# A change to a kernel

A Trainium2 kernel in raw Bass. Each change is traced through the code before it is run; then its result is given, and at the end why.

## The inputs

From the reference program:

~~~python
D_MODEL = 1024
BATCH = 1
SEQ = 512
DEPTH = 2
N_MIXERS = 2
N_HGRN_LAYERS = (DEPTH + 1) // 2
N_ATTN_LAYERS = DEPTH // 2
HGRN_EXPAND = 128
HGRN_HEADS = D_MODEL // HGRN_EXPAND
HGRN_KEY_DIM = HGRN_EXPAND
HGRN_VAL_DIM = D_MODEL // HGRN_HEADS
HGRN_QK_WIDTH = HGRN_HEADS * HGRN_KEY_DIM
HGRN_V_WIDTH = HGRN_HEADS * HGRN_VAL_DIM
HGRN_IN_WIDTH = 2 * HGRN_QK_WIDTH + 2 * HGRN_V_WIDTH
HGRN_CHUNK = 64
ATTN_HEAD_DIM = 128
DILATED_GROUPS = ((128, 1), (512, 4), (2048, 16))
HEADS_PER_GROUP = 4
N_GROUPS = len(DILATED_GROUPS)
ATTN_HEADS = HEADS_PER_GROUP * N_GROUPS
ATTN_WIDTH = ATTN_HEADS * ATTN_HEAD_DIM
ROPE_THETA = 10000.0
D_FF = ((8 * D_MODEL // 3 + 255) // 256) * 256
NORM_EPS = 1e-6
DEPTH_2 = 1
NSA_HEADS = 8
NSA_KV_GROUPS = 2
NSA_HPG = NSA_HEADS // NSA_KV_GROUPS
NSA_HEAD_DIM = 64
N_NSA_BRANCH = 3
CMP_LEN = 32
CMP_STRIDE = 16
CMP_HIDDEN = 128
SLC_LEN = 64
SLC_TOPK = 16
WINDOW = 512
Q_BLOCK = 128
FORCE_SCORE = 1.0e4
GLA_HEADS = 4
GLA_DK = 64
def setup_inputs(seed=0):
    out = dict(first_inputs(seed))
    for name, value in second_inputs(seed + 1).items():
        if name != "x":
            out[name + "_2"] = value
    return out
def setup_inputs(seed=0):
    import zlib
    import numpy as np
    out = dict(_drawn_inputs(seed))
    spreads = {}
    factors = {'hgrn_out_norm': 3.049,
     'norm_mix_2': 3.783,
     'cmp_pe_k_2': 8.0,
     'cmp_pe_v_2': 22.821,
     'gla_gate_b_2': 3.461,
     'gla_norm_2': 7.57,
     'norm_ffn_2': 12.243}
    for name, (base, spread) in spreads.items():
        noise = np.random.default_rng([zlib.crc32(name.encode()), seed]).standard_normal(out[name].shape)
        drawn = base * np.exp(spread * noise) if base else spread * noise
        out[name] = jnp.asarray(drawn.astype(out[name].dtype))
    for name, factor in factors.items():
        out[name] = (out[name] * factor).astype(out[name].dtype)
    return out
~~~

## The kernel

This version passes the check below. Parts that the changes do not touch are left out, as marked.

~~~python
import concourse.bass as bass
from concourse import mybir
from contextlib import ExitStack
F32 = mybir.dt.float32
R32 = mybir.dt.float32r
U32 = mybir.dt.uint32
ALU = mybir.AluOpType
ACT = mybir.ActivationFunctionType
AX = mybir.AxisListType
P = 128
T = 512
D = 1024
DC = D // P
# ... lines 14 to 16 left out
HEADS_H = 8
C = 128
NCH = T // C
LEVELS = 7
# ... lines 21 to 34 left out
SLOT = 11 * P
HC = FC // 2
ARENA = 28736
H_AT = ARENA - DC * T
SECTIONS = [
    ("hgrn", 4 * HEADS_H, 8 * P), ("hgrn_out", DC, 8 * P),
# ... lines 41 to 47 left out
WIDTH = {name: width for name, _, width in SECTIONS}
FIRST = {}
_n = 0
for _name, _units, _ in SECTIONS:
    FIRST[_name] = _n
# ... lines 53 to 57 left out
SPLIT = [(name, k) for name, units, _ in SECTIONS for k in range(units) if (name, k) not in PLAIN]
SPLIT_AT = {unit: n for n, unit in enumerate(SPLIT)}
def split_use(section, k, i=None, per=0):
    n = SPLIT_AT[(section, k)]
    done = n + 1 if i is None else i * per + (n + 1)
    if n < 2:
        return n % 2, done, None
    last, lk = SPLIT[n - 2]
    free = FIRST[last] + lk + 1
    return n % 2, done, free if i is None else i * per + free
def two_later(section, k):
    return SPLIT[SPLIT_AT[(section, k)] + 2]
def ring_use(section, k, i=None, per=0):
    n = FIRST[section] + k
    count = 16 * (n // RING + 1)
    return n % RING, count if i is None else i * (16 * per // RING) + count
def program(nc, a, out):
    names = """x_loaded norm_consts consts_loaded w_hi w_lo u_tmp u_hi u_lo_even u_lo_odd g_full g_hi g_lo o_full o_hi o_lo
        m_full m_hi m_lo spilled reloaded nsa_consts w_used h_ready sq_ready sq_sum ms_ready rstd lb_steps
        sig_f sig_q sig_g vf_ready forget key query silu_g log_f cum dec_in dec_out chunk_decay
        x_ready vt_ps vt_ready kt_ps kt_ready score_ps scores st_ps states o_ps o_sq o_ms o_rstd o_scaled
        gate_norm up_norm gate_sig gate_silu stored credit
        av_ready raw_ready rope_cos rope_sin qk_ready sc_ps sc_masked sc_negmax p_exp swapped mix_top mix_diff
        mix_exp mix_mass mix_sum mix_recip mix_weight swapped_back p_norm pt_ps pt_ready ao_ps ao_hi ao_lo
        nt_ready nrot_ps nrope_cos nrope_sin nrope ntm_ready ngate_ready gv_ready cmp_loaded kvpe_zero kvpe
# ... lines 83 to 89 stand in the diff
        s = {n: ctx.enter_context(nc.semaphore(n)) for n in names}
        w_ready = [ctx.enter_context(nc.semaphore(f"w_ready{r}")) for r in range(RING)]
        LINE = 1024
        base = (nc.sbuf_base + 31) // 32 * 32
        arena_at = (base + 511) // 512 * 512
        us_at = (arena_at + 4 * ARENA + LINE - 1) // LINE * LINE
        ctx.enter_context(nc.sbuf_tensor("below", [P, (arena_at - base) // 4], F32))
        arena = sb("arena", ARENA)
        ctx.enter_context(nc.sbuf_tensor("between", [P, (us_at - arena_at) // 4 - ARENA], F32))
        h = arena[:, H_AT:ARENA].rearrange("p (c t) -> p c t", c=DC)
        hid = nc.alloc_sbuf_tensor_at("hid", [P, 2, HC, T], R32, offset=arena_at)
        ao_split = nc.alloc_sbuf_tensor_at("ao_split", [P, 2, GROUPS * HPG, T], R32, offset=arena_at)
        us = ctx.enter_context(nc.sbuf_tensor("u_split", [P, 2, DC, T], R32))
        ws = ctx.enter_context(nc.sbuf_tensor("w_split", [P, 2, 2, SLOT], R32))
        ring = sb("ring", RING, SLOT)
        rs = sb("rs_norm", T)
        gains = sb("gains_sb", NORMS, DC)
        ident = sb("ident_sb", P)
        ones = sb("ones_sb", P)
        lvl_mask = sb("lvl_mask_sb", LEVELS, P // 2)
        reset = sb("reset_sb", T)
        small = sb("small", 16)
        hgain, ggain, eps, waited = [small[:, n:n + 1] for n in range(4)]
# ... lines 113 to 123 left out
        ps = ctx.enter_context(nc.psum_tensor("ps", [P, 8, 512], F32))
        def views(used=0):
            at = [used]
            def take(*shape):
                n = 1
                for x in shape:
                    n *= x
                v = arena[:, at[0]:at[0] + n]
                at[0] += n
                assert at[0] <= ARENA, at[0]
                if len(shape) == 2:
                    v = v.rearrange("p (a b) -> p a b", a=shape[0])
                if len(shape) == 3:
                    v = v.rearrange("p (a b c) -> p a b c", a=shape[0], b=shape[1])
                return v
            return take
        take = views(used=2 * HC * T)
        sq_, sf_, sg_ = take(T), take(T), take(T)
        vf, fg, key0, qry0, lf = take(T), take(T), take(T), take(T), take(T)
        key = [key0, arena[:, 8 * T:9 * T]]
        qry = [qry0, arena[:, 9 * T:10 * T]]
        sgl, bcum = take(T), take(T)
        dec = take(LEVELS + 2, T)
        vT = take(NCH, C)
        kT = take(NCH, C)
        sc_mat = take(T)
        st = take(NCH, P)
        chd = take(NCH)
        osq, ors, otmp = take(T), take(T), take(T)
# ... lines 153 to 158 stand in the diff
        omlb, lb = lbt[:, 6], lbt[:, 5]
        take = views()
        take(GROUPS * HPG, T)
        aV = take(GROUPS, TT * T).rearrange("p g (b n) -> p g b n", b=TT)
        scm = take(4 * T)
        PTs = take(4 * T)
        QK = [take(2 * GROUPS, T) for _ in range(2)]
        raw, tsin = take(2, T), take(2, T)
        own0, stats, e_mix = take(2, TT), take(2, GROUPS, TT), take(GROUPS, TT)
        top, z_sum, z_rec, w0 = [take(TT) for _ in range(4)]
        assert 48 * T + 60 <= H_AT
        SC = [scm[:, 0:1024].rearrange("p (b n) -> p b n", b=4), scm[:, 1024:1536].rearrange("p (b n) -> p b n", b=4),
              scm[:, 1536:2048].rearrange("p (b n) -> p b n", b=4)]
        SC_BANKS = [ps[:, 4:6].rearrange("p a (b n) -> p (a b) n", b=2), ps[:, 6].rearrange("p (b n) -> p b n", b=4),
                    ps[:, 7].rearrange("p (b n) -> p b n", b=4)]
        take = views()
        gdec = take(LEVELS + 2, T)
        gsc, gst, gosq, gors = take(T), take(NCH, P), take(T), take(T)
        gkT = take(3 * P)
        gsig, gsr = take(T), take(2, T)
        la, qg, kg = take(2, T), take(2, T), take(2, T)
        vG = take(TT, HEADS_G * P)
        gchd = take(2, NCH)
        zab, lrS = arena[:, 11 * T:13 * T].rearrange("p (a t) -> p a t", a=2), arena[:, 10 * T:11 * T]
        ngate = take(TT, 3 * HEADS_N)
        hsig, hidk, kc = take(2, 2 * NB), take(2 * NB), take(NB)
        cmx, csum, crec, cw = [take(TT, HEADS_N) for _ in range(4)]
        nmax, nneg, nsum, nrec, nw = [take(2, TT) for _ in range(5)]
        take = views(used=28 * T)
# ... lines 188 to 191 left out
        take = views(used=H_AT)
# ... lines 193 to 198 left out
        shared = arena[:, 0:5120]
# ... lines 200 to 203 left out
        take = views(used=2 * HC * T)
        msig, mtmp = take(4, T), take(2, T)
        assert 2 * HC * T + 6 * T <= 28 * T
        def tokens(g, b):
            return slice(b * P, (b + 1) * P) if g == 0 else slice(b, T, RESIDUES)
# ... lines 209 to 223 left out
        def _(sp):
# ... lines 225 to 228 left out
            for name, units, width in SECTIONS:
                w, n0 = a["w_" + name], FIRST[name]
# ... lines 231 to 238 left out
                if loops > 1:
                    with sp.Fori(0, loops) as i:
                        for k in range(k0, k0 + RING):
                            r = (n0 + k) % RING
                            sp.wait_ge(s["w_used"], i * RING + (n0 + k - RING + 1))
# ... lines 244 to 246 left out
                for k in range(k0, units):
                    r = (n0 + k) % RING
                    sp.wait_ge(s["w_used"], n0 + k - RING + 1)
# ... lines 250 to 269 left out
        def _(pe):
# ... lines 271 to 277 left out
            def unit(section, k, act, bank, i=None, per=0, n=8, ready=None, part=None):
                r, v, _ = split_use(section, k, i, per)
                lo, hi = part or (0, n)
                if lo == 0:
                    pe.wait_ge(s["w_lo"], v)
                for c in range(lo, hi):
                    if ready is not None:
                        ready(c)
                    w = slice(c * P, (c + 1) * P)
                    nc.tensor.matmul(ps[:, bank], ws[:, 0, r, w], act[:, 0, c], start=c == 0, stop=False)
                    nc.tensor.matmul(ps[:, bank], ws[:, 0, r, w], act[:, 1, c], start=False, stop=False)
                    m = nc.tensor.matmul(ps[:, bank], ws[:, 1, r, w], act[:, 0, c], start=False, stop=c == n - 1)
                return m
            THIRDS = ((0, 3), (3, 6), (6, 8))
            def used(m):
                m.then_inc(s["w_used"], 1)
# ... lines 294 to 298 left out
            def u_chunk(m):
                def ready(c):
                    pe.wait_ge(s["u_lo_odd"] if c % 2 else s["u_lo_even"], 4 * m + c // 2 + 1)
                return ready
            def project(section, k_upd, act, sem):
                def chunk(c):
                    pe.wait_ge(sem, c + 1)
                with pe.Fori(0, DC // RING) as i:
                    for j in range(RING):
                        pe.wait_ge(s["h_ready"], i * RING + (8 * k_upd + j + 1))
                        used(unit(section, j, act, j % 2, i, RING, ready=None if j else chunk))
            def ffn(f, k_upd, m):
                for half in range(2):
                    gu, down, G = f"gu{f}{'ab'[half]}", f"down{f}{'ab'[half]}", HC * (2 * f + half)
                    def tile(j, i=None, ready=None):
                        at = G + j + 1 if i is None else i * 2 + (G + j + 1)
                        pe.wait_ge(s["g_full"], at)
                        if ready is not None:
                            pe.wait_ge(s["h_ready"], h_done(k_upd - 1, DC - 2))
                        used(unit(gu, 2 * j, us, 2 * (j % 2), i, 4, ready=ready))
                        if ready is not None:
                            mean_square((1, 3, 6)[f])
                            pe.wait_ge(s["h_ready"], h_done(k_upd - 1, DC - 1))
                        used(unit(gu, 2 * j + 1, us, 2 * (j % 2) + 1, i, 4))
                    tile(0, ready=None if half else u_chunk(m))
# ... lines 324 to 330 left out
                    with pe.Fori(0, DC // 4) as i:
                        for j in range(4):
                            pe.wait_ge(s["h_ready"], i * 4 + (8 * (k_upd + half) + j + 1))
                            used(unit(down, j, hid, 4 + j % 2, i, 4, n=HC, ready=hid_chunk if j == 0 else None))
            BANK = (1, 0, 2, 3)
            FREED = ("sig_f", "query", "silu_g", "vf_ready")
            def hgrn_project(head, k, ready=None, part=None):
                name, first, *loop = hgrn_unit(head, k)
                if head != 0 and (part is None or part[0] == 0):
                    pe.wait_ge(s[FREED[k]], cnt(later(head, -1), 1, 1))
                m = unit(name, first, us, BANK[k], *loop, ready=ready, part=part)
                if part is None or part[1] == 8:
                    used(m)
            def chunk_scores(head, it, dv, k_, q_, rows, first_x=True, between=lambda n: None):
                for c in range(NCH):
                    t = slice(c * C, (c + 1) * C)
                    m = nc.tensor.matmul(ps[:, 4, t], k_[rows, t], q_[rows, t], start=True, stop=True)
                m.then_inc(s["score_ps"], 1)
                for n, levels in enumerate(LEVEL_PAIRS, 1):
# ... lines 350 to 353 left out
                    for k, l in enumerate(levels):
                        for c in range(NCH):
                            t, at = slice(c * C, (c + 1) * C), (k * NCH + c) * C // 2
# ... lines 357 to 359 left out
                    m.then_inc(s["score_ps"], 1)
                    if n < len(LEVEL_PAIRS):
                        between(n - 1)
            def chunk_states(keys, values):
                for c in range(NCH - 1):
                    m = nc.tensor.matmul(ps[:, 6, c * C:(c + 1) * C], keys(c), values(c), start=True, stop=True)
                m.then_inc(s["st_ps"], 1)
            def chunk_outputs(head, it, values, sc, stv, dv, rows):
                pe.wait_ge(s["scores"], cnt(head, 8, 8))
                pe.wait_ge(s["states"], cnt(head, 3, 3))
                pe.wait_ge(s["x_ready"], cnt(it, 9, 9))
                for c in range(NCH):
                    t = slice(c * C, (c + 1) * C)
                    m = nc.tensor.matmul(ps[:, 7, t], values(c), sc[:, t], start=True, stop=c == 0)
                    if c:
                        m = nc.tensor.matmul(ps[:, 7, t], stv[rows, c], dv[rows, L_STATE, t], start=False, stop=True)
                m.then_inc(s["o_ps"], 1)
            def output_mean_square(head, sq):
                pe.wait_ge(s["o_sq"], cnt(head, 1, 1))
                nc.tensor.matmul(ps[:, 6], ones[:], sq, start=True, stop=True).then_inc(s["o_ms"], 1)
            ALL = slice(0, P)
            LAST_HEAD = ((0, 3, 5), (0, 5, 6), (1, 0, 1))
# ... lines 382 to 390 stand in the diff
                pe.wait_ge(s["vf_ready"], cnt(head, 1, 1))
                if not last:
                    pe.wait_ge(s["o_rstd"], cnt(head, 2, 2))
                for c in range(NCH):
                    m = nc.tensor.transpose(ps[:, 3 if last else 6, c * C:(c + 1) * C], vf[:, c * C:(c + 1) * C], ident[:])
                m.then_inc(s["vt_ps"], 1)
                x = (head if isinstance(head, int) else head[1]) % 2
                pe.wait_ge(s["key"], cnt(head, 1, 1))
                pe.wait_ge(s["query"], cnt(head, 1, 1))
                more = not last
                chunk_scores(head, head, dec, key[x], qry[x], ALL,
                             between=lambda n: hgrn_project(nxt, 2, part=THIRDS[n]) if more else hgrn_out(*LAST_HEAD[n]))
                pe.wait_ge(s["vt_ready"], cnt(head, 1, 1))
                if last:
                    pe.wait_ge(s["o_rstd"], 2 * head + 2)
                pe.wait_ge(s["x_ready"], cnt(head, 9, 8))
                for c in range(NCH - 1):
                    m = nc.tensor.transpose(ps[:, 6, c * C:(c + 1) * C], dec[:, L_END, c * C:(c + 1) * C], ident[:])
                m.then_inc(s["kt_ps"], 1)
                if more:
                    hgrn_project(nxt, 3, part=(0, 4))
                else:
                    hgrn_out(0, 6, 7)
                pe.wait_ge(s["kt_ready"], cnt(head, 1, 1))
                chunk_states(lambda c: kT[:, c], lambda c: vT[:, c])
                if more:
                    hgrn_project(nxt, 3, part=(4, 8))
                else:
                    hgrn_out(1, 1, 3)
                chunk_outputs(head, head, lambda c: vT[:, c], sc_mat, st, dec, ALL)
                if not isinstance(head, int):
                    hgrn_project(nxt2, 0)
                elif more:
                    hgrn_out(0, 0, 3)
                else:
                    hgrn_out(1, 3, 5)
                output_mean_square(head, osq)
                if not isinstance(head, int):
                    hgrn_project(nxt2, 1)
                elif last:
                    hgrn_out(1, 5, 7)
            pe.wait_ge(s["norm_consts"], 32)
            mean_square(0)
            for k in range(4):
                hgrn_project(0, k, ready=None if k else u_chunk(0))
            for k in range(2):
# ... lines 437 to 447 stand in the diff
                    w = slice(cc * width, (cc + 1) * width)
                    uh, ul = us[:, 0, c0 + cc, toks], us[:, 1, c0 + cc, toks]
                    nc.tensor.matmul(o, uh, ws[:, 0, rr, w], start=first and cc == 0, stop=False)
                    nc.tensor.matmul(o, uh, ws[:, 1, rr, w], start=False, stop=False)
                    m = nc.tensor.matmul(o, ul, ws[:, 0, rr, w], start=False, stop=last and cc == per - 1)
                return m
            mean_square(2)
            for g in range(GROUPS):
                base = 4 * (g % 2)
                for n in range(4):
                    rr, v, _ = split_use("attn_v", 4 * g + n)
                    pe.wait_ge(s["w_lo"], v)
                    if g == 0:
                        u_chunk(2)(2 * n)
                        u_chunk(2)(2 * n + 1)
                    for tt in range(TT):
                        if g == 2 and n == 0:
                            pe.wait_ge(s["av_ready"], tt + 1)
                        m = by_tokens(ps[:, base + tt], rr, 2, 512, 2 * n, tokens(g, tt), n == 0, n == 3)
                    used(m)
            def qk_tile(N):
                if N >= 4:
# ... lines 470 to 472 left out
                used(unit("attn_qk", N, us, N % 4))
# ... lines 474 to 492 left out
            def attn_out(k):
                n, second = k // 8 * 4 + k % 4, k % 8 // 4
                rr, v, _ = split_use("attn_out", k)
                pe.wait_ge(s["w_lo"], v)
                rows = ps[:, n].rearrange("p (b m) -> p b m", b=TT)
                for c in range(6):
                    g, j, w = c % 3, 2 * second + c // 3, slice(c * P, (c + 1) * P)
                    oh, ol = ao_split[:, 0, g * HPG + j], ao_low(g, j)
                    nc.tensor.matmul(ps[:, n], ws[:, 0, rr, w], oh, start=not second and c == 0, stop=False)
                    nc.tensor.matmul(rows, ws[:, 0, rr, w], ol, start=False, stop=False)
                    m = nc.tensor.matmul(ps[:, n], ws[:, 1, rr, w], oh, start=False, stop=second == 1 and c == 5)
                used(m)
            def attn_core(j):
# ... lines 506 to 512 left out
                for n, g in enumerate((1, 2, 0)):
                    hd = slice(j * P, (j + 1) * P)
# ... lines 515 to 549 left out
            def fm_tile(n):
                if n >= 2:
                    pe.wait_ge(s["nt_ready"], n - 1)
                used(unit("gla_fm", n, us, n % 2, ready=None if n else u_chunk(4)))
            def token_major(section, units, per, width, base, freed=lambda tt: None, after=lambda n: None):
                for n in range(units):
                    rr, v, _ = split_use(section, n)
# ... lines 557 to 562 left out
                    used(m)
# ... lines 564 to 567 left out
            used(unit("gla_lr", 0, us, 0))
# ... lines 569 to 581 left out
            def mid(name, part=None):
                if part is None or part[0] == 0:
                    sem, v = MID_FREED[name]
                    pe.wait_ge(s[sem], v)
                m = unit("mid", MID_UNIT[name], us, MID_BANK[name], part=part)
                if part is None or part[1] == 8:
                    used(m)
# ... lines 589 to 598 left out
            def compress_hidden(x):
                pe.wait_ge(s["kvpe"], 8 * (x + 1))
                pe.wait_ge(s["nrope_sin"], x + 1)
                for half in range(2):
# ... lines 603 to 607 left out
                    used(m)
            def compress_out():
                pe.wait_ge(s["cmp_loaded"], 32)
                pe.wait_ge(s["hid"], 2)
# ... lines 612 to 617 left out
            def compressed_scores():
# ... lines 619 to 622 left out
                for tt in range(TT):
                    for hh in range(HEADS_N):
                        rows = slice(hh // 4 * HD, hh // 4 * HD + HD)
# ... lines 626 to 628 left out
            def gla_scores(hh, weave):
                p, I = hh // 2, HEADS_H + hh
                rows = slice(hh % 2 * HD, hh % 2 * HD + HD)
# ... lines 632 to 634 left out
            def gla_keys(p):
                pe.wait_ge(s["o_rstd"], 2 * (HEADS_H + 2 * p) + 2)
# ... lines 637 to 640 left out
            def gla_states(hh):
                pe.wait_ge(s["kt_ready"], HEADS_H + hh // 2 + 1)
                pe.wait_ge(s["o_rstd"], 2 * (HEADS_H + hh) + 2)
                chunk_states(lambda c: gkT[:, c * P:(c + 1) * P], lambda c: vG[:, c, hh * P:(hh + 1) * P])
            def gla_outputs(hh):
                I = HEADS_H + hh
                rows = slice(hh % 2 * HD, hh % 2 * HD + HD)
                pe.wait_ge(s["o_scaled"], I)
# ... lines 649 to 701 left out
            def nsa_scores(e):
                hh, x = divmod(e, 2)
                rows = slice(hh // 4 * HD, hh // 4 * HD + HD)
# ... lines 705 to 722 left out
            def nsa_values(e):
# ... lines 724 to 727 left out
                vcols = slice(x * P + hh // 4 * HD, x * P + hh // 4 * HD + HD)
                rows = slice(hh % 2 * HD, hh % 2 * HD + HD)
# ... lines 730 to 735 left out
            pe.wait_ge(s["o_scaled"], HEADS_H + HEADS_G)
# ... lines 737 to 746 left out
            for j in range(DC):
                b = 4 * (j % 2)
                pe.wait_ge(s["merged"], j + 1)
                if j == 1:
                    pe.wait_ge(s["oa_acc"], HEADS_N)
                used(unit("merge", 3 * j, us, b))
                used(unit("merge", 3 * j + 1, us, b + 1))
# ... lines 754 to 762 left out
                used(m)
            project("mix_out", 7, hid, s["m_lo"])
# ... lines 765 to 767 left out
        def _(act):
            def hi(section, k, i=None, per=0):
                r, v = ring_use(section, k, i, per)
                slot, _, free = split_use(section, k, i, per)
                w = WIDTH[section]
                if free is not None:
                    act.wait_ge(s["w_used"], free)
                act.wait_ge(w_ready[r], v)
                nc.scalar.copy(ws[:, 0, slot, 0:w], ring[:, r, 0:w]).then_inc(s["w_hi"], 1)
            def norm(n, nxt=None):
                m = NORM_INPUT[n]
                for c in range(DC):
                    if n == 0:
                        act.wait_ge(s["x_loaded"], 16 * 8)
                    else:
                        act.wait_ge(s["h_ready"], h_done(NORM_AFTER[n], c))
# ... lines 784 to 796 left out
            def early_norm(n, section, nxt, weights=lambda c: None):
                m = NORM_INPUT[n]
                for c in range(DC):
# ... lines 800 to 804 left out
                    act.wait_ge(s["h_ready"], h_done(NORM_AFTER[n], c))
# ... lines 806 to 818 left out
            def ffn(f, nxt):
                for half in range(2):
                    gu, down, G = f"gu{f}{'ab'[half]}", f"down{f}{'ab'[half]}", HC * (2 * f + half)
                    def tile(j, i=None):
# ... lines 823 to 833 left out
                        dst = hid[:, 0, j] if i is None else hid[:, 0, bass.ds(i * 2 + j, 1)].rearrange("p a t -> p (a t)")
# ... lines 835 to 846 left out
            def decay_exps(it, dv, part):
                lo, hi, ready = ((5, 7, 2), (3, 5, 4), (0, 3, 7), (7, 8, 8))[part]
                act.wait_ge(s["dec_in"], cnt(it, 8, ready))
# ... lines 850 to 858 left out
            def output_rstd(head, r):
                act.wait_ge(s["o_ms"], cnt(head, 1, 1))
                nc.scalar.activation(r, ps[:, 6], ACT.Ln, scale=1.0 / P, bias=eps[:, 0:1]).then_inc(s["o_rstd"], 1)
                act.wait_ge(s["o_rstd"], cnt(head, 2, 3))
                nc.scalar.activation(r, r, ACT.Exp, scale=-0.5).then_inc(s["o_rstd"], 1)
            act.wait_ge(s["credit"], 2)
            norm(0, "hgrn")
            def hgrn_sigmoid(head, k, dst, done):
                src = (1, 0, 2)[k]
                act.wait_ge(s["w_used"], cnt(head, 4, FIRST["hgrn"] + k + 1))
                if head != 0 and k:
                    act.wait_ge(s[("", "query", "silu_g")[k]], cnt(later(head, -1), 1, 1))
                nc.scalar.activation(dst, ps[:, src], ACT.Sigmoid).then_inc(s[done], 1)
# ... lines 872 to 874 left out
            def hgrn_value(head):
                act.wait_ge(s["w_used"], cnt(head, 4, FIRST["hgrn"] + 4))
# ... lines 877 to 895 left out
            def hgrn_head(head):
# ... lines 897 to 909 left out
                if more:
                    hi(*hgrn_unit(nxt2, 0)) if not isinstance(head, int) else hi("hgrn_out", 0)
# ... lines 912 to 914 left out
                    hi(*hgrn_unit(nxt2, 1)) if not isinstance(head, int) else hi("hgrn_out", 1)
# ... lines 916 to 921 left out
                output_rstd(head, ors)
                act.wait_ge(s["o_full"], cnt(head, 1, 1))
                dst = (hid[:, 0, head] if isinstance(head, int) else
                       hid[:, 0, bass.ds(head[0] * 2 + head[1], 1)].rearrange("p a t -> p (a t)"))
# ... lines 926 to 929 left out
            early_norm(1, "hgrn_out", "gu0a")
            ffn(0, "attn_v")
            norm(2, "attn_v")
            for g in range(GROUPS):
                for k in range(4 * g + 2, 4 * g + 6):
                    hi("attn_v", k) if k < 12 else hi("attn_qk", k - 12)
                for tt in range(TT):
                    act.wait_ge(s["w_used"], FIRST["attn_v"] + 4 * (g + 1))
# ... lines 938 to 940 left out
            def take_raw(N, weights=True):
                if weights:
                    qk_weights(N + 2)
                act.wait_ge(s["w_used"], FIRST["attn_qk"] + N + 1)
# ... lines 945 to 1001 left out
            def take_fm(section, k, bank, dst, scale=1.0):
                act.wait_ge(s["w_used"], FIRST[section] + k + 1)
# ... lines 1004 to 1009 left out
            act.wait_ge(s["w_used"], FIRST["gla_lr"] + 1)
# ... lines 1011 to 1021 left out
            for tt in range(TT):
                act.wait_ge(s["w_used"], FIRST["gla_v"] + 4)
# ... lines 1024 to 1034 left out
            for tt in range(TT):
                act.wait_ge(s["w_used"], FIRST["nsa_tm"] + 2)
# ... lines 1037 to 1043 left out
            def output_gate(n):
                name = f"r{n}"
                ahead("mid", MID_UNIT[name])
                act.wait_ge(s["w_used"], FIRST["mid"] + MID_UNIT[name] + 1)
# ... lines 1048 to 1053 left out
            def hidden_sigmoid(x):
                act.wait_ge(s["w_used"], FIRST["mid"] + MID_UNIT["wv1" if x else "wk1"] + 1)
# ... lines 1056 to 1086 left out
            for g in range(2):
                for k in range(4):
                    rows = slice(32 * k, 32 * k + 32)
# ... lines 1090 to 1125 left out
            for j in range(DC):
                for k in range(2):
                    hi("merge", 3 * (j + 1) + k) if j + 1 < DC else hi("mix_out", k)
                    act.wait_ge(s["w_used"], FIRST["merge"] + 3 * j + k + 1)
# ... lines 1130 to 1134 left out
                nc.scalar.copy(hid[:, 0, j], mtmp[:, j % 2]).then_inc(s["m_hi"], 1)
# ... lines 1136 to 1143 left out
        def _(pool):
            def lo(section, k, i=None, per=0):
                slot, done, _ = split_use(section, k, i, per)
                r, _ = ring_use(section, k)
                w = WIDTH[section]
                pool.wait_ge(s["w_hi"], done)
                nc.gpsimd.tensor_tensor(ws[:, 1, slot, 0:w], ring[:, r, 0:w], ws[:, 0, slot, 0:w].bitcast(F32),
# ... lines 1151 to 1172 left out
            def ffn(f):
                for half in range(2):
                    gu, down, G = f"gu{f}{'ab'[half]}", f"down{f}{'ab'[half]}", HC * (2 * f + half)
                    def tile(j, i=None):
# ... lines 1177 to 1179 left out
                        dst, src = ((hid[:, 1, j], hid[:, 0, j]) if i is None else
                                    [hid[:, x, bass.ds(i * 2 + j, 1)].rearrange("p a t -> p (a t)") for x in (1, 0)])
# ... lines 1182 to 1220 left out
            def hgrn_head(head):
# ... lines 1222 to 1225 left out
                elif head == HEADS_H - 2:
                    hgrn_decayed(nxt, {4: lambda: lo("hgrn_out", 0), 7: lambda: lo("hgrn_out", 1)})
                pool.wait_ge(s["o_hi"], cnt(head, 1, 1))
                dst, src = ((hid[:, 1, head], hid[:, 0, head]) if isinstance(head, int) else
                            [hid[:, x, bass.ds(head[0] * 2 + head[1], 1)].rearrange("p a t -> p (a t)") for x in (1, 0)])
                nc.gpsimd.tensor_tensor(dst, otmp, src.bitcast(F32), ALU.subtract).then_inc(s["o_lo"], 1)
# ... lines 1232 to 1234 left out
            early_norm(1, "hgrn_out", "gu0a")
# ... lines 1236 to 1287 left out
            for j in range(DC):
# ... lines 1289 to 1291 left out
                nc.gpsimd.tensor_tensor(hid[:, 1, j], mtmp[:, j % 2], hid[:, 0, j].bitcast(F32), ALU.subtract
# ... lines 1293 to 1296 left out
        def _(dve):
            def norm(n, done=None):
# ... lines 1299 to 1304 left out
                for c in range(DC):
                    if m is not None and c >= 4:
                        dve.wait_ge(s["u_lo_odd"] if c % 2 else s["u_lo_even"], 4 * m + (c - 4) // 2 + 1)
                    nc.vector.scalar_tensor_tensor(out=h[:, c] if m is None else utmp[:, c % 4], in0=h[:, c],
                                                   scalar=gains[:, n, c:c + 1], in1=rs[:], op0=ALU.mult, op1=ALU.mult
                                                   ).then_inc(done if m is None else s["u_tmp"], 1)
# ... lines 1311 to 1316 left out
            def add_square(n, c):
# ... lines 1318 to 1320 left out
                nc.vector.tensor_tensor(nacc, nsq[:, 0] if c == 1 else nacc, nsq[:, c % 4], ALU.add
                                        ).then_inc(s["sq_sum"], 1)
            def early_input(n, c):
                m = NORM_INPUT[n]
                if c >= 4:
                    dve.wait_ge(s["u_lo_odd"] if c % 2 else s["u_lo_even"], 4 * m + (c - 4) // 2 + 1)
                dve.wait_ge(s["h_ready"], h_done(NORM_AFTER[n], c))
                nc.vector.tensor_scalar(utmp[:, c % 4], h[:, c], gains[:, n, c:c + 1], None, ALU.mult
                                        ).then_inc(s["u_tmp"], 1)
                if c >= 2:
                    add_square(n, c - 1)
                if c % 2:
                    dve.wait_ge(s["u_hi"], 8 * m + c + 1)
                    nc.vector.tensor_tensor(us[:, 1, c], utmp[:, c % 4], us[:, 0, c].bitcast(F32), ALU.subtract
                                            ).then_inc(s["u_lo_odd"], 1)
            def residual_and_input(section, norm):
                for c in range(DC):
                    dve.wait_ge(s["w_used"], FIRST[section] + c + 1)
                    nc.vector.tensor_tensor(h[:, c], h[:, c], ps[:, c % 2], ALU.add).then_inc(s["h_ready"], 1)
                    early_input(norm, c)
            def residual(section, base, norm=None):
                loops = DC if norm is None else DC // 2
                with dve.Fori(0, loops // 2) as i:
                    for j in range(2):
                        dve.wait_ge(s["w_used"], i * 2 + (FIRST[section] + j + 1))
                        hj = h[:, bass.ds(i * 2 + j, 1)].rearrange("p a t -> p (a t)")
                        nc.vector.tensor_tensor(hj, hj, ps[:, base + j], ALU.add).then_inc(s["h_ready"], 1)
                for j in range(loops, DC):
                    dve.wait_ge(s["w_used"], FIRST[section] + j + 1)
                    nc.vector.tensor_tensor(h[:, j], h[:, j], ps[:, base + j % 2], ALU.add).then_inc(s["h_ready"], 1)
                    for c in {5: (1, 2, 3), 6: (4, 5), 7: (6,)}.get(j, ()):
                        add_square(norm, c)
            def ffn(f, norm):
                for half in range(2):
                    gu, down, G = f"gu{f}{'ab'[half]}", f"down{f}{'ab'[half]}", HC * (2 * f + half)
                    def tile(j, i=None, first=False):
# ... lines 1357 to 1360 left out
                        dve.wait_ge(s["w_used"], at(FIRST[gu] + 2 * j + 1, 4))
# ... lines 1362 to 1364 left out
                        dve.wait_ge(s["w_used"], at(FIRST[gu] + 2 * j + 2, 4))
# ... lines 1366 to 1381 left out
            nc.vector.memset(start[:, 1:2], 0.0).then_inc(s["h_ready"], 2)
            nc.vector.memset(start[:, 3:4], 0.0).then_inc(s["merged"], 2)
            nc.vector.memset(lbt[:, 7, 0:1], 0.0).then_inc(s["o_lo"], 1)
            nc.vector.memset(start[:, 2:3], 0.0).then_inc(s["o_rstd"], 2)
# ... lines 1386 to 1388 left out
            def cumulate(it, b, log_decay):
                nc.vector.tensor_tensor_scan(b, reset[:], log_decay, 0.0, ALU.mult, ALU.add).then_inc(s["cum"], 1)
# ... lines 1391 to 1408 left out
            def gather_scores(head, sc, after=lambda n: None):
                dve.wait_ge(s["score_ps"], cnt(head, 5, 1))
                nc.vector.tensor_tensor(sc.rearrange("p (c t) -> p c t", c=NCH), ps[:, 4].rearrange("p (c t) -> p c t", c=NCH),
                                        ident[:, None, :].broadcast_to((P, NCH, P)), ALU.mult).then_inc(s["scores"], 1)
                after(0)
                for n, levels in enumerate(LEVEL_PAIRS, 1):
                    dve.wait_ge(s["score_ps"], cnt(head, 5, n + 1))
                    for k, l in enumerate(levels):
                        done, mm = LEVELS - l, 1 << l
                        dve.wait_ge(s["scores"], cnt(head, 8, done))
                        pv = ps[:, 4 + n % 2, k * T // 2:(k + 1) * T // 2].rearrange("p (c b m) -> p c b m", c=NCH, m=mm)
                        sv = sc.rearrange("p (c b h m) -> p c b h m", c=NCH, h=2, m=mm)[:, :, :, 1]
                        mk = lvl_mask[:, l].rearrange("p (b m) -> p b m", m=mm)[:, None].broadcast_to((P, NCH, P // 2 // mm, mm))
                        nc.vector.memset(waited[:], 0.0)
                        nc.vector.copy_predicated(sv, mk.bitcast(U32), pv).then_inc(s["scores"], 1)
                        after(done)
            def chain_states(head, it, stv, ends):
                dve.wait_ge(s["st_ps"], cnt(head, 1, 1))
                nc.vector.tensor_copy(stv[:, 1], ps[:, 6, 0:C]).then_inc(s["states"], 1)
                for c in (1, 2):
                    dve.wait_ge(s["states"], cnt(head, 3, c))
                    dve.wait_ge(s["chunk_decay"], cnt(it, 1, 1))
                    nc.vector.scalar_tensor_tensor(out=stv[:, c + 1], in0=stv[:, c], scalar=ends[:, c:c + 1],
                                                   in1=ps[:, 6, c * C:(c + 1) * C], op0=ALU.mult, op1=ALU.add
                                                   ).then_inc(s["states"], 1)
# ... lines 1434 to 1440 stand in the diff
            norm(0)
            dve.wait_ge(s["consts_loaded"], ALL_CONSTANTS)
            lbs = s["lb_steps"]
            nc.vector.tensor_tensor(lbt[:, 3], lbl[:, 0], lbl[:, 1], ALU.max).then_inc(lbs, 1)
            dve.wait_ge(lbs, 1)
            nc.vector.tensor_tensor(lbt[:, 3], lbt[:, 3], lbl[:, 2], ALU.max).then_inc(lbs, 1)
            dve.wait_ge(lbs, 2)
            for r in range(3):
                nc.vector.tensor_tensor(lbt[:, r], lbl[:, r], lbt[:, 3], ALU.subtract).then_inc(lbs, 1)
            dve.wait_ge(lbs, 6)
            nc.vector.tensor_tensor(lbt[:, 3], lbt[:, 0], lbt[:, 1], ALU.add).then_inc(lbs, 1)
            dve.wait_ge(lbs, 7)
            nc.vector.tensor_tensor(lbt[:, 3], lbt[:, 3], lbt[:, 2], ALU.add).then_inc(lbs, 1)
            dve.wait_ge(lbs, 8)
            nc.vector.reciprocal(lbt[:, 4], lbt[:, 3]).then_inc(lbs, 1)
            dve.wait_ge(lbs, 9)
            nc.vector.tensor_tensor(lb, lbt[:, 0], lbt[:, 4], ALU.mult).then_inc(lbs, 1)
            dve.wait_ge(lbs, 10)
            nc.vector.tensor_scalar(omlb, lb, -1.0, 1.0, ALU.mult, ALU.add).then_inc(lbs, 1)
            dve.wait_ge(lbs, 11)
            def hgrn_gates(head):
                x = (head if isinstance(head, int) else head[1]) % 2
                col = bass.ds(head[0] * 2 + head[1], 1) if not isinstance(head, int) else slice(head, head + 1)
                dve.wait_ge(s["sig_f"], cnt(head, 1, 1))
                nc.vector.tensor_scalar(fg, sf_, omlb[:, col], lb[:, col], ALU.mult, ALU.add).then_inc(s["forget"], 1)
                dve.wait_ge(s["forget"], cnt(head, 1, 1))
                nc.vector.tensor_scalar(key[x], fg, -1.0, 1.0, ALU.mult, ALU.add).then_inc(s["key"], 1)
# ... lines 1468 to 1474 left out
            exponents(0, bcum, lf, dec)
            def hgrn_head(head):
                nxt = later(head, 1)
                more = head != HEADS_H - 1
                def prepare(n):
                    if n == 0:
                        dve.wait_ge(s["scores"], cnt(head, 8, 1))
                        hgrn_silu(head)
                    if not more:
                        return
                    if n == 0:
                        hgrn_gates(nxt)
                    if n == 2:
                        dve.wait_ge(s["log_f"], cnt(nxt, 1, 1))
                        dve.wait_ge(s["dec_out"], cnt(head, 5, 5))
                        cumulate(nxt, bcum, lf)
                    for l in {3: (6, 5), 4: (4, 3), 6: (2, 1), 7: (0,)}.get(n, ()):
                        level_exponents(bcum, dec, l)
                gather_scores(head, sc_mat, prepare)
                chain_states(head, head, st, chd)
                if more:
                    end_exponents(bcum, dec)
# ... lines 1497 to 1503 stand in the diff
                dve.wait_ge(s["raw_ready"], N + 1)
                for lower in (0, 64):
                    src, dst = slice(lower, lower + 64), slice(64 - lower, 128 - lower)
                    nc.vector.tensor_tensor(tsin[dst, N % 2], ps[src, N % 4], sin_a[src], ALU.mult
                                            ).then_inc(s["rope_sin"], 1)
                dve.wait_ge(s["rope_sin"], 2 * N + 2)
                dve.wait_ge(s["rope_cos"], N + 1)
                qk, x, y = QK[N // 6 % 2][:, N % 6], raw[:, N % 2], tsin[:, N % 2]
                if N % 6 == 0:
                    qk, x, y = by_query(0, qk), in_order(x), in_order(y)
                nc.vector.tensor_tensor(qk, x, y, ALU.add).then_inc(s["qk_ready"], 1)
            def masked_max(j, g):
                dve.wait_ge(s["sc_ps"], 3 * j + g + 1)
                mask = win_mask[:] if g == 0 else res_mask[:, g - 1:g].broadcast_to((P, TT, P))
                nc.vector.scalar_tensor_tensor(out=SC[g], in0=SC_BANKS[g], scalar=float(P) ** -0.5, in1=mask,
                                               op0=ALU.mult, op1=ALU.add).then_inc(s["sc_masked"], 1)
                dve.wait_ge(s["sc_masked"], 3 * j + g + 1)
                nc.vector.tensor_reduce(own0[:, 0] if g == 0 else stats[:, 0, g], SC[g], AX.X, ALU.max, negate=True
                                        ).then_inc(s["sc_negmax"], 1)
            def mix_tops(j):
                dve.wait_ge(s["p_exp"], 12 * j + 4)
                for r in range(RESIDUES):
# ... lines 1526 to 1534 left out
            def weigh(j):
# ... lines 1536 to 1539 left out
                nc.vector.tensor_reduce(z_sum, stats[:, 1].rearrange("p g r -> p r g"), AX.X, ALU.add).then_inc(s["mix_sum"], 1)
# ... lines 1541 to 1581 left out
            for n in range(DC):
                dve.wait_ge(s["w_used"], FIRST["attn_out"] + n // 4 * 8 + 4 + n % 4 + 1)
                nc.vector.tensor_tensor(h[:, n], h[:, n], ps[:, n], ALU.add).then_inc(s["h_ready"], 1)
                early_input(3, n)
            ffn(1, 4)
            norm(4, s["h_ready"])
# ... lines 1588 to 1593 left out
            def add_sin(x):
# ... lines 1595 to 1597 left out
                nc.vector.tensor_tensor(dst, dst, nsin[:, x % 2], ALU.add).then_inc(s["nrope"], 1)
            def block_inputs(x):
                dve.wait_ge(s["kvpe_zero"], 2)
                dve.wait_ge(s["nt_ready"], 6 + x)
                for g in range(2):
                    src = slice(g * HD, (g + 1) * HD)
                    kv = kvraw[src, x].rearrange("p (n l o) -> p o l n", l=8, o=2)
                    pos = pos_kv[src, x].rearrange("p (l o) -> p o l", o=2)
                    for odd in range(2):
                        for hi in range(2):
                            dst = kvp[odd * HD:(odd + 1) * HD, x, 8 * hi:8 * hi + 8, g * NB:g * NB + 31]
                            nc.vector.tensor_tensor(dst, kv[:, odd, :, hi:hi + 31],
                                                    pos[:, odd, 8 * hi:8 * hi + 8, None].broadcast_to((HD, 8, 31)),
                                                    ALU.add).then_inc(s["kvpe"], 1)
            def hidden_silu(x):
                dve.wait_ge(s["hid_sig"], x + 1)
                if x == 0:
                    nc.vector.tensor_tensor(hidk, hsig[:, 0], ps[:, 2, 0:2 * NB], ALU.mult).then_inc(s["hid"], 1)
                    return
                for g in range(2):
                    src = slice(g * NB, (g + 1) * NB)
# ... lines 1619 to 1621 left out
                m.then_inc(s["hid"], 1)
            SH = (P, TT, HEADS_N, NB)
            mk = cmp_mask[:].rearrange("p k (t n) -> p k t n", t=TT)
            def compressed_shift():
                cs = ps[:, 2:4].rearrange("p g (t h n) -> p g t h n", t=TT, h=4)
                dve.wait_ge(s["cs_ps"], 1)
                for g in range(2):
                    nc.vector.tensor_tensor(sC[:, :, 4 * g:4 * g + 4], cs[:, g],
                                            mk[:, 0, :, None, :].broadcast_to((P, TT, 4, NB)), ALU.add
# ... lines 1631 to 1635 left out
            def compressed_weights():
                dve.wait_ge(s["cs_exp"], 1)
                nc.vector.tensor_reduce(csum, sC, AX.X, ALU.add).then_inc(s["cs_sum"], 1)
# ... lines 1639 to 1651 left out
            def gla_scaled(hh):
                I = HEADS_H + hh
                dve.wait_ge(s["o_rstd"], 2 * I + 4)
                nc.vector.scalar_tensor_tensor(out=goT[:, hh], in0=ps[:, 7], scalar=ggain[:, 0:1], in1=gors,
                                               op0=ALU.mult, op1=ALU.mult).then_inc(s["o_scaled"], 1)
            def gla_gated(hh):
                dve.wait_ge(s["o_scaled"], HEADS_H + hh + 1)
# ... lines 1659 to 1661 left out
            for p in range(2):
                nc.vector.tensor_scalar(la[:, p], ps[:, 2 + p], gbias[:, p:p + 1], None, ALU.add).then_inc(s["z_b"], 1)
# ... lines 1664 to 1711 left out
            def nsa_stats(i, x):
                base = ps[:, 3 * x:3 * x + 3].rearrange("p a n -> p (a n)")
                dve.wait_ge(s["ns_ps"], i * 2 + (x + 1))
                for tt in range(TT):
                    diag = base[:, BOFF[tt] + tt * P:BOFF[tt] + (tt + 1) * P]
                    nc.vector.tensor_tensor(diag, diag, res_mask[:, 0], ALU.add).then_inc(s["ns_masked"], 1)
# ... lines 1718 to 1734 left out
            def nsa_add(i, odd):
                dve.wait_ge(s["no_ps"], i * 4 + (2 * odd + 2))
                rows = slice(odd * HD, odd * HD + HD)
                o = oaT[rows, i] if isinstance(i, int) else oaT[rows, bass.ds(i, 1)].rearrange("p a t -> p (a t)")
                nc.vector.tensor_tensor(o, o, ps[rows, 6 + odd], ALU.add).then_inc(s["oa_acc"], 1)
# ... lines 1740 to 1761 left out
            for j in range(DC):
                b, x = 4 * (j % 2), 2 * (j % 2)
                dve.wait_ge(s["w_used"], FIRST["merge"] + 3 * j + 3)
                dve.wait_ge(s["mg_sig"], 2 * j + 2)
                nc.vector.tensor_tensor(msig[:, x], msig[:, x], ps[:, b + 2], ALU.mult).then_inc(s["mg_a"], 1)
                nc.vector.tensor_tensor(msig[:, x + 1], msig[:, x + 1], ps[:, b + 3], ALU.mult).then_inc(s["merged"], 1)
                dve.wait_ge(s["mg_a"], j + 1)
                dve.wait_ge(s["merged"], j + 3)
                if j >= 2:
                    dve.wait_ge(s["m_lo"], j - 1)
                nc.vector.tensor_tensor(mtmp[:, j % 2], msig[:, x], msig[:, x + 1], ALU.add).then_inc(s["m_full"], 1)
            dve.wait_ge(s["reloaded"], 16)
            residual_and_input("mix_out", 6)
# ... lines 1775 to 1884 left out
~~~

## The check

Each version is built for the chip and then run in the instruction-level simulator with its race detector on. The run must end, and the outputs must be finite and agree with the reference within bounds. A version can fail by a data race, a semaphore race, a deadlock, NaN or inf, wrong values, a read of memory that it has not written, or a refusal by the build. The simulator fills memory that was never written with NaN and refuses most reads of bytes that still belong to an earlier tile.

## Change 1, to the kernel above

~~~diff
--- before.py
+++ after.py
@@ -83,7 +83,7 @@
         hid_sig hid kc_ps kc_ready vc_ps vbd cs_ps cs_masked cs_max cs_sub cs_exp cs_sum cs_rec cs_gate cs_valid cs_w
         ct_ps ct_ready co_ps oa_ready ns_ps ns_masked ns_max ns_neg ns_exp nt_ps npt_ready no_ps n_rec n_w ns_scaled
         oa_acc gz_ps z_b z_abs z_exp z_ln z_min log_a gr_sig gr_silu gb_ready mg_sig mg_a
-        merged""".split()
+        merged lone""".split()
     with ExitStack() as ctx:
         def sb(name, *shape):
             return ctx.enter_context(nc.sbuf_tensor(name, [P, *shape], F32))
@@ -153,6 +153,7 @@
         lbl = arena[:, 10 * T:10 * T + 3 * DC].rearrange("p (a b) -> p a b", a=3)
         lbt = arena[:, 10 * T + 32:10 * T + 32 + 8 * DC].rearrange("p (a b) -> p a b", a=8)
         L_END, L_STATE = LEVELS, LEVELS + 1
+        sqg = arena[:, 8 * T:10 * T].rearrange("p (a t) -> p a t", a=2)
         take = views(used=2 * HC * T)
         sgate, gtmp = take(2, T), take(2, T)
         nsq, utmp, nacc, gnorm = take(4, T), take(4, T), take(T), take(2, T)
@@ -382,9 +383,14 @@
             def hgrn_out(k, lo, hi):
                 if lo == 0:
                     pe.wait_ge(s[("query", "sig_f")[k]], HEADS_H)
-                m = unit("hgrn_out", k, hid, k, ready=lambda c: pe.wait_ge(s["o_lo"], c + 2), part=(lo, hi))
-                if hi == DC:
-                    used(m)
+                unit("hgrn_out", k, hid, k, n=DC - 1, ready=lambda c: pe.wait_ge(s["o_lo"], c + 2), part=(lo, hi))
+            def hgrn_out_lone(k):
+                r, _, _ = split_use("hgrn_out", k)
+                c, lone = DC - 1, ps[:, 4 + k % 2]
+                w = slice(c * P, (c + 1) * P)
+                nc.tensor.matmul(lone, ws[:, 0, r, w], hid[:, 0, c], start=True, stop=False)
+                nc.tensor.matmul(lone, ws[:, 0, r, w], hid[:, 1, c], start=False, stop=False)
+                used(nc.tensor.matmul(lone, ws[:, 1, r, w], hid[:, 0, c], start=False, stop=True))
             def hgrn_head(head):
                 nxt, nxt2 = later(head, 1), later(head, 2)
                 last = head == HEADS_H - 1
@@ -437,11 +443,13 @@
                 hgrn_project(1, k)
             pe.wait_ge(s["consts_loaded"], ALL_CONSTANTS)
             over_heads(pe, hgrn_head)
-            hgrn_out(0, 7, DC)
-            hgrn_out(1, 7, DC)
+            pe.wait_ge(s["o_lo"], HEADS_H + 1)
+            hgrn_out_lone(0)
+            hgrn_out_lone(1)
             for k in range(2, DC):
                 pe.wait_ge(s["h_ready"], k + 1)
-                used(unit("hgrn_out", k, hid, k % 2))
+                unit("hgrn_out", k, hid, k % 2, n=DC - 1)
+                hgrn_out_lone(k)
             ffn(0, 1, 1)
             def by_tokens(o, rr, per, width, c0, toks, first, last):
                 for cc in range(per):
@@ -1434,7 +1442,11 @@
             def head_output(head, gain, r, tmp, gate, dst, done):
                 dve.wait_ge(s["o_sq"], cnt(head, 1, 1))
                 nc.vector.scalar_tensor_tensor(out=tmp, in0=ps[:, 7], scalar=gain[:, 0:1], in1=gate,
-                                               op0=ALU.mult, op1=ALU.mult).then_inc(s["o_scaled"], 1)
+                                               op0=ALU.mult, op1=ALU.mult
+                                               ).then_inc(done if head == HEADS_H - 1 else s["o_scaled"], 1)
+                if head == HEADS_H - 1:
+                    nc.vector.memset(waited[:], 0.0).then_inc(s["o_scaled"], 1)
+                    return
                 dve.wait_ge(s["o_scaled"], cnt(head, 1, 1))
                 dve.wait_ge(s["o_rstd"], cnt(head, 2, 4))
                 nc.vector.tensor_tensor(dst, tmp, r, ALU.mult).then_inc(done, 1)
@@ -1497,7 +1509,16 @@
                 dve.wait_ge(s["o_lo"], cnt(head, 1, 1))
                 head_output(head, hgain, ors, otmp, sgl, otmp, s["o_full"])
             over_heads(dve, hgrn_head)
-            residual_and_input("hgrn_out", 1)
+            dve.wait_ge(s["o_rstd"], 2 * HEADS_H + 2)
+            for c in range(DC):
+                dve.wait_ge(s["w_used"], FIRST["hgrn_out"] + c + 1)
+                if c >= 2:
+                    dve.wait_ge(s["lone"], 2 * c - 2)
+                nc.vector.tensor_tensor(sqg[:, c % 2], ps[:, 4 + c % 2], ors, ALU.mult).then_inc(s["lone"], 1)
+                nc.vector.tensor_tensor(h[:, c], h[:, c], ps[:, c % 2], ALU.add).then_inc(s["lone"], 1)
+                dve.wait_ge(s["lone"], 2 * c + 2)
+                nc.vector.tensor_tensor(h[:, c], h[:, c], sqg[:, c % 2], ALU.add).then_inc(s["h_ready"], 1)
+                early_input(1, c)
             ffn(0, 2)
             norm(2)
             def rope(N):
~~~

### Trace

1. The hunks, in order.
- The names list gains semaphore `lone`.
- `sqg` is a new view at arena columns 8T to 10T.
- `hgrn_out` now covers chunks 0..6 with `n=DC - 1`. `hgrn_out_lone(k)` does chunk 7 into bank `4 + k % 2` and increments `w_used`.
- After the heads, PE waits `o_lo >= 9`, runs the lone pieces for k=0 and 1, then unit plus lone for k=2..7.
- `head_output` for head 7 signals `done` (`o_full`) on the scalar_tensor_tensor, a memset of `waited` raises `o_scaled`, and the rstd multiply is skipped.
- The DVE residual loop multiplies the lone bank by `ors`, adds both parts into `h`, then calls `early_input(1, c)`.

2. Algebra. Head 7 formerly wrote `tmp * r` into chunk 7 of `hid`. `r` comes from a matmul with `ones`, so it is the same in all partitions and depends only on the token column. The projection sums over partitions of chunk 7, so the factor per column can be applied after the matmul. Output bank [P, T] times `ors` [P, T] gives the same product. The hi/lo split of the unscaled value is still a relative split, so precision keeps its order.

3. Accumulation groups. Are all chunks covered once, with start and stop correct?
- k=0: (0,3) at head 6, then (3,5), (5,6), (6,7).
- k=1: (0,1), (1,3), (3,5), (5,7).
- With n=7, stop falls at c=6 and start at c=0. Chunk 7 has its own start and stop in bank 4 or 5.
- For k>=2, `part` is None and `n` is 7, so `unit` runs 0..6.
- Three matmuls hi·hi, hi·lo, lo·hi are repeated in the lone piece, with w at columns 896..1023 of the slot. Complete.

4. Weight slots. `unit` waits `w_lo` when lo == 0. The lone piece has no such wait, but it uses the same slot after that unit on the same engine. `w_used` is raised only by the last lone matmul, so the slot is not recycled before it. The order of increments stays 0, 1, 2..7. The Trainium skill's TensorE page states that MATMULs start and complete in program order, so one increment covers the unit's earlier matmuls in bank k%2 too.

5. Chunk 7 readiness. `o_lo` starts with one increment from the memset of `lbt[:, 7, 0:1]`, and head c brings it to c+2. Eight heads make 9 = `HEADS_H + 1`. The lo subtraction waits `o_hi`, so both halves of `hid[:, :, 7]` are present.

6. Banks 4 and 5, first use. They held the scores of head 7, read by DVE in `gather_scores`. PE waited `scores` at `cnt(head, 8, 8)` in `chunk_outputs` before this point, which is the eighth and last predicated copy. The first lone write is safe.

7. Banks 4 and 5, reuse. For k=2 PE waits `h_ready >= 3`. The initial memset gives 2 and c=0's final add gives 3. That add follows a wait `lone >= 2`, meaning both PSUM reads of c=0 are complete. For k=5: `h_ready >= 6`, given by c=3. For k=7: 8, given by c=5. PE writes one bank pair while DVE reads the other parity: no same-bank access.

8. The start of ffn(0). The first gu unit uses bank 0 after `h_done(0, 6)`, so c=6's reads of banks 0 and 4 are over. Bank 1 waits for c=7. The mean square's bank is in lines left out; its sum needs `add_square` results, which DVE issues after c=7's PSUM reads, and those reads are confirmed by the `lone` wait before the final add.

9. The `ors` lifetime. `o_rstd` begins at 2 and gains 2 per head: 18 after head 7. The loop waits `2 * HEADS_H + 2` = 18, the completed Exp. Position: takes from 22T give `osq` at 45T+4, `ors` at 46T+4, `otmp` at 47T+4. The early norm views `nsq`, `utmp`, `nacc`, `gnorm` end at 37T. No overlap while the loop runs.

10. ACT order with the rstd wait gone from the o_full path. Could head 7's o_full now release something while Ln still reads bank 6? ACT runs `output_rstd(head, ors)` first, and its own wait for 17 confirms Ln before Exp. Only then does it wait `o_full` and copy the hi part. No circular wait: `o_full` needs `o_sq`, `o_ms` needs `o_sq`, and neither needs the other.

11. `otmp` and bank 7. DVE waits `o_lo` at 8 before head 7's write of `otmp`, so head 6's lo is done. The read of bank 7 is ordered to later PE work through o_full, o_hi, o_lo >= 9. The memset carrying `o_scaled` is not the reader, but the PE wait of step 5 already covers that read. The total for `o_scaled` stays 8, so the gla wait `I = 8` is still reachable. `waited` is scratch written by DVE alone in the printed lines.

12. `sqg` bytes. HC is 11, so `hid[:, 0, 0..7]` is 0..8T and `hid[:, 1, 0]` begins at 11T; `lbl` begins at 10T. 8T..10T is `key[1]` and `qry[1]`, which head 7 uses. PE reads them in `chunk_scores`, before w_used of unit 0. The decayed products built from them are waited by PE with `x_ready` at `cnt(it, 9, 9)`, 72 for head 7. DVE's first `sqg` write waits `w_used`, so it follows both. The next owner is `hid[:, 0, 8]` in ffn(0), which comes after norm 1, hence after c=7.

13. `sqg` reuse. `lone >= 2c - 2` at c=2 is 2, which does not include c=0's third instruction, the reader of `sqg[:, 0]`. Is that read open? `early_input(1, 0)` waits `h_ready` for c=0, which that reader increments, and PE's unit 2 also waited h_ready 3 before raising w_used. At c=7 the same lines cover c=5. Closed despite the weak count.

14. Read after write on `h`. The first add and the multiply each raise `lone`; the wait 2c+2 is 2 at c=0, 8 at c=3, 16 at c=7, all increments so far. Then the third instruction reads both. `lone` has only DVE increments and DVE waits. `h_ready` still gets one per chunk, after the full sum, so ACT's early norm sees finished values.

15. Operands and space. The multiply takes PSUM and SBUF, the first add SBUF and PSUM, the second two SBUF operands starting at partition 0. All are legal for VectorE. The names list comes to roughly 142 semaphores plus the ring's few. `sqg` takes no new space.

16. Weighing. No open place remains. The riskiest new access is the `sqg` rewrite with its low `lone` count, closed by the `h_ready` wait in `early_input`; next is bank 4/5 reuse, closed by `pe.wait_ge(s["h_ready"], k + 1)`. The forecast is that the version passes.

Verdict before the run: it passes the check (chance of passing: 86 in 100).

### Result

The version passed the check. It also gave the right result on a Trainium2 chip.

## Why change 1 passed

A near version deadlocked:

~~~text
DeadlockException: Deadlock detected!
simulate(): machine quiescent with 19 timeline(s) still parked — deadlock:
  core 0 I-11284: parked on SemWait { wait: SyncWait { sync_type: semaphore, id: 103, ant_name: Some("w_hi"), wait_mode: sem_ge_imm, wait_value: Some(229), wait_reg: None }, receive_overhead_ns: 35 }
  core 0 I-13240: parked on SemWait { wait: SyncWait { sync_type: semaphore, id: 153, ant_name: Some("o_rstd"), wait_mode: sem_ge_imm, wait_value: Some(20), wait_reg: None }, receive_overhead_ns: 7 }
[cut]
~~~

From that version to this one:

~~~diff
--- before.py
+++ after.py
@@ -1446,4 +1446,5 @@
                                                ).then_inc(done if head == HEADS_H - 1 else s["o_scaled"], 1)
                 if head == HEADS_H - 1:
+                    nc.vector.memset(waited[:], 0.0).then_inc(s["o_scaled"], 1)
                     return
                 dve.wait_ge(s["o_scaled"], cnt(head, 1, 1))
~~~

The easiest thing to break is a count. For head 7, `head_output` now sends the increment of its scalar_tensor_tensor to `done`, which is `o_full`. Heads 0 to 6 give `o_scaled` 7, and `nc.vector.memset(waited[:], 0.0).then_inc(s["o_scaled"], 1)` supplies the eighth before the early return.

Later PE code counts on eight. `gla_outputs(0)` has `I = HEADS_H + hh` = 8 and waits `pe.wait_ge(s["o_scaled"], I)`. The near version lacks only the memset, so `o_scaled` stays at 7 and this wait cannot pass.

Its message shows I-13240 parked on `o_rstd` at 20. That is the value of `dve.wait_ge(s["o_rstd"], 2 * I + 4)` in `gla_scaled(0)`: 2 at the start, 16 from eight heads, 2 from the first gla head. Those last two need that head's output and mean square from PE. DVE would raise `o_scaled` only after that wait, so the two wait on each other. The pairing is likely, because the PE wait is not in the printed part of the message; the `w_hi` 229 wait is likely downstream.

The rule comes from the code: thresholds are absolute counts, so a redirected increment that a later wait counts on must be replaced, or the later thresholds lowered. The data stays ordered as well: bank 7's read is carried by `o_full`, and the skipped `ors` multiply is done after the projection, behind `dve.wait_ge(s["o_rstd"], 2 * HEADS_H + 2)`, which is 18.

The trace in hindsight. The forecast was right. Step 11 decides it: it counts `o_scaled` to 8 with the memset and ties that to the gla wait for 8, exactly the count the near version misses. Step 16 ranks the `sqg` rewrite as riskiest instead, but that step does not undo the count.

One detail of step 6 is false: the eighth increment of `scores` comes from the seventh and last predicated copy, because the first comes from the `ident` multiply. Its conclusion stands, since the wait for eight still covers every read of banks 4 and 5. The semaphore list recounts to 142, and the `ors` and `otmp` offsets, the `o_rstd` total of 18 and the `h_ready` values hold.

Step 8 rested partly on the left-out `mean_square`; step 13 used `h_done`, whose body is not printed. The pass supports both in the simulator, and the correct chip result is separate evidence that the rewritten sum is right there.

To carry over. When a change redirects or skips an instruction that raised a semaphore, recount that semaphore's total at every later absolute wait, including waits in later phases that share it.
